# A change to a kernel

A Trainium2 kernel in Tile for eight cores. Each change is traced through the code before it is run; then its result is given, and at the end why.

## The inputs

From the reference program:

~~~python
D_MODEL = 2048
BATCH = 1
SEQ = 256
DEPTH = 2
CHUNK = 64
N_EVEN = (DEPTH + 1) // 2
N_ODD = DEPTH // 2
D_A = D_MODEL // 2
A_HEADS = 8
A_HEAD_DIM = D_A // A_HEADS
CONV_W = 4
LRU_C = 8.0
D_B = D_MODEL // 2
B_GROUPS = 8
B_GROUP_DIM = D_B // B_GROUPS
B_BLOCK = 128
C_HEADS = 8
C_HEAD_DIM = (D_MODEL // 2) // C_HEADS
D_C = C_HEADS * C_HEAD_DIM
SB_QBLOCK = 128
D_D = D_MODEL // 2
POOL_WINDOWS = (2, 4, 8, 16)
D_GROUPS = len(POOL_WINDOWS)
D_GROUP_DIM = D_D // D_GROUPS
D_FF = -(-8 * D_MODEL // (3 * 256)) * 256
ALPHA = (2 * DEPTH) ** 0.25
BETA = (8 * DEPTH) ** -0.25
EPS = 1e-5
kernel_name = "hybrid_rglru_gmlp_stickbreak_pool_deepnorm"
_first_inputs = setup_float32
_narrow_inputs = setup_float32
~~~

The reference program's inputs, by name, type and shape, before any split over the cores:

~~~text
x: bfloat16 [1, 256, 2048]
c: bfloat16 [1, 2048]
ada_w: bfloat16 [2, 2048, 12288]
ada_b: bfloat16 [2, 12288]
norm_g: bfloat16 [2, 2, 2048]
norm_b: bfloat16 [2, 2, 2048]
ffn_w_gate: bfloat16 [2, 2048, 5632]
ffn_w_up: bfloat16 [2, 2048, 5632]
ffn_w_down: bfloat16 [2, 5632, 2048]
ab_w_in: bfloat16 [1, 2048, 4096]
ab_conv_w: bfloat16 [1, 4, 1024]
ab_conv_b: bfloat16 [1, 1024]
ab_w_r: bfloat16 [1, 8, 128, 128]
ab_b_r: bfloat16 [1, 8, 128]
ab_w_i: bfloat16 [1, 8, 128, 128]
ab_b_i: bfloat16 [1, 8, 128]
ab_lambda: bfloat16 [1, 1024]
ab_vnorm_g: bfloat16 [1, 1024]
ab_vnorm_b: bfloat16 [1, 1024]
ab_w_s: bfloat16 [1, 8, 128, 128]
ab_b_s: bfloat16 [1, 8, 128]
ab_w_out: bfloat16 [1, 2048, 2048]
cd_w_in: bfloat16 [1, 2048, 4096]
cd_w_pool: bfloat16 [1, 4, 256, 256]
cd_pool_scale: bfloat16 [1, 1024]
cd_w_out: bfloat16 [1, 2048, 2048]
~~~

## The kernel

This version passes the check below. Parts that the changes do not touch are left out, as marked.

~~~python
from concourse import mybir
import concourse.bass as bass
from concourse.masks import make_identity
BF = mybir.dt.bfloat16
F32 = mybir.dt.float32
ACT = mybir.ActivationFunctionType
OP = mybir.AluOpType
AX = mybir.AxisListType
ALL = ("core_a", "core_b", "hbm")
G8 = [list(range(8))]
H_Y0, H_R0, H_A0, H_A1, H_R1, H_Y1, H_R2 = 14, 20, 58, 65, 67, 81, 91
ALPHA = 4 ** 0.25
EPS = 1e-5
def input_shard_spec():
    return {
        "ffn_w_gate": (None, None, ALL),
        "ffn_w_up": (None, None, ALL),
        "ffn_w_down": (None, ALL, None),
        "ab_w_in": (None, ALL, None),
        "ab_w_out": (None, None, ALL),
        "cd_w_out": (None, None, ALL),
        "ab_w_r": (None, ALL, None, None),
        "ab_w_i": (None, ALL, None, None),
        "ab_b_r": (None, ALL, None),
        "ab_b_i": (None, ALL, None),
        "ab_lambda": (None, ALL),
        "ab_conv_w": (None, None, ALL),
        "ab_conv_b": (None, ALL),
        "ab_vnorm_g": (None, ALL),
        "ab_vnorm_b": (None, ALL),
        "ab_w_s": (None, ALL, None, None),
        "ab_b_s": (None, ALL, None),
        "norm_g": (None, None, ALL),
        "norm_b": (None, None, ALL),
    }
R_VG, R_VB, R_BS = 0, 32, 64
R_ADA, R_NG, R_NB, R_PS, R_CW, R_BR, R_BI, R_LAM, R_CB = 1, 33, 41, 65, 73, 77, 78, 79, 80
def kernel(tc, ins, outs):
    nc = tc.nc
    pid = nc.partition_id()
    with (
# ... lines 42 to 44 left out
        tc.sbuf_pool(name="scr", bufs=2) as sp,
        tc.psum_pool(name="mm", bufs=6) as pm,
        tc.psum_pool(name="aux", bufs=2) as pa,
        tc.manual_schedule(engines={mybir.EngineType.SP, mybir.EngineType.PE, mybir.EngineType.DVE, mybir.EngineType.Activation}),
    ):
        body(tc, nc, pid, ins, outs[0], cp, wp, ap, sp, pm, pa)
def body(tc, nc, pid, ins, out, cp, wp, ap, sp, pm, pa):
    V, S, T, P, SY = nc.vector, nc.scalar, nc.tensor, nc.gpsimd, nc.sync
    def mm():
        return pm.tile([128, 512], F32, name="mm")
    def aux(dt=F32):
        return pa.tile([128, 512 if dt == F32 else 1024], dt, name="aux", tag="aux")
    hist = []
    small = []
    held = []
    def load(dst, src):
        i = SY.dma_start(out=dst, in_=src)
        if len(hist) > 2 and small:
            SY.dma_start(out=small[0][0], in_=small[0][1])
            small.pop(0)
        n = 1
        for d in dst.shape:
            n *= d
        keep = 8 if len(hist) <= 20 else 3 if n > 170000 else 4
        if len(hist) >= keep:
            tc.add_manual_dep(
                i.ins, hist[-keep].ins.name,
                mybir.DependencyInfo(mybir.DependencyClass.Sync, mybir.DependencyReason.DATA),
                reason="keep few loads in flight")
        if held:
            tc.add_manual_dep(
                i.ins, held.pop().ins.name,
                mybir.DependencyInfo(mybir.DependencyClass.Sync, mybir.DependencyReason.DATA),
                reason="let an exchange go first")
        hist.append(i)
    W = {}
    QORD = (3, 0, 1, 2)
    def load_ada(l, t):
        v = ins["ada_w"][l].rearrange("(p k) (t n) -> p k t n", p=128, t=6)
        W["ada", l, t] = ts = []
        for h in range(2):
            t_ = wp.tile([128, 8, 256], BF, name="ada", bufs=6)
            ts.append(t_)
            for j in range(2):
                load(t_[:, 4 * j:4 * j + 4, :], v[:, 8 * h + 4 * j:8 * h + 4 * j + 4, t, bass.ds(pid * 256, 256)])
                yield
    def load_wout(l, name):
        v = ins[name][0].rearrange("(k p) n -> p k n", p=128)
        W["wout", l] = ts = []
        for h in range(4):
            t_ = wp.tile([128, 4, 256], BF, name="wout", bufs=4)
            ts.append(t_)
            load(t_[:], v[:, 4 * h:4 * h + 4, :])
            yield
    def load_gu(l):
        W["gu", l] = res = []
        for a, (c0, n) in enumerate(((0, 384), (384, 320))):
            res.append([[], []])
            for c in range(4):
                for h, nm in enumerate(("ffn_w_gate", "ffn_w_up")):
                    t_ = wp.tile([128, 4, n], BF, name=f"gu{a}", bufs=8)
                    res[-1][h].append(t_)
                    load(t_[:], ins[nm][l].rearrange("(k p) n -> p k n", p=128)[:, 4 * c:4 * c + 4, c0:c0 + n])
                    yield
    wd5 = wp.tile([128, 2048], BF, name="wd5")
    def load_wd(l):
        W["wd", l] = ws = []
        for k in range(6):
            n = 128 if k < 5 else 64
            t_ = wp.tile([128, 2048], BF, name="wd", bufs=5) if k < 5 else wd5
            ws.append(t_)
            for h in range(2):
                load(t_[0:n, h * 1024:(h + 1) * 1024], ins["ffn_w_down"][l][k * 128:k * 128 + n, h * 1024:(h + 1) * 1024])
                yield
    def load_win0():
        W["win", 0] = t_ = wp.tile([128, 2, 4096], BF, name="win")
        v = ins["ab_w_in"][0].rearrange("(k p) n -> p k n", p=128)
        for q in QORD:
            for h in range(2):
                c0 = q * 1024 + h * 512
                load(t_[:, :, c0:c0 + 512], v[:, :, c0:c0 + 512])
                yield
    def load_win1():
        W["win", 1] = t_ = wp.tile([128, 16, 512], BF, name="win1", tag="win")
        v = ins["cd_w_in"][0].rearrange("(k p) (t n) -> p k t n", p=128, t=4)
        for q in (1, 0, 2, 3):
            for h in range(4):
                load(t_[:, 4 * h:4 * h + 4, q * 128:(q + 1) * 128], v[:, 4 * h:4 * h + 4, q, bass.ds(pid * 128, 128)])
                yield
    def load_wpool():
        W["wpool"] = t_ = ap.tile([128, 4, 2, 256], BF, name="wpool", tag="wp", bufs=1)
        load(t_[:], ins["cd_w_pool"][0].rearrange("g (a p) e -> p g a e", p=128))
        yield
# ... lines 138 to 160 left out
    def pump(upto, hold=None):
        while count[0] < upto:
            next(stream, None)
            count[0] += 1
        if hold is not None and count[0] == upto:
            held.append(hold)
    idf = cp.tile([128, 128], F32, name="idf")
    make_identity(nc, idf[:])
    cc16 = cp.tile([128, 16], BF, name="cc16")
    S.dma_start(out=cc16[:], in_=ins["c"][0].rearrange("(p k) -> p k", p=128))
    xo = cp.tile([128, 2, 256], BF, name="xo")
    S.dma_start(out=xo[:], in_=ins["x"][0].rearrange("(t p) d -> p t d", p=128)[:, :, bass.ds(pid * 256, 256)])
    lamc = cp.tile([128, 1], BF, name="lamc")
    S.dma_start(out=lamc[:], in_=ins["ab_lambda"].rearrange("a p -> p a"))
    rowsa = cp.tile([128, 128], BF, name="rowsa")
    V.memset(rowsa[:], 0.0)
    rows = cp.tile([128, 128], BF, name="rows")
# ... lines 178 to 180 left out
        S.dma_start(out=rowsa[12 * j:12 * j + 12, :], in_=adab[:, bass.ds(pid * 256 + j * 128, 128)])
    wri = cp.tile([128, 2, 128], BF, name="wri")
    wsr = cp.tile([128, 128], BF, name="wsr")
    small.extend((
        (rows[R_VG:R_VG + 1, :], ins["ab_vnorm_g"][:, :]),
        (rows[R_VB:R_VB + 1, :], ins["ab_vnorm_b"][:, :]),
# ... lines 187 to 192 left out
        (rows[R_BI:R_BI + 1, :], ins["ab_b_i"][0]),
        (rows[R_CB:R_CB + 1, :], ins["ab_conv_b"][:, :]),
        (wri[:, 0, :], ins["ab_w_r"][0, 0]),
        (wri[:, 1, :], ins["ab_w_i"][0, 0]),
        (wsr[:], ins["ab_w_s"][0, 0]),
    ))
    pump(16)
    win0 = W["win", 0]
    zs = [wp.tile([128, 8, 256], BF, name="zs", tag="wd", bufs=5) for _ in range(4)]
    idb = cp.tile([128, 128], BF, name="idb")
    V.tensor_copy(out=idb[:], in_=idf[:])
    th = sp.tile([128, 16], F32, name="thc", bufs=1)
    S.activation(out=th[:], in_=cc16[:], func=ACT.Tanh, scale=0.5)
    V.tensor_scalar(out=th[:], in0=th[:], scalar1=0.5, scalar2=0.5, op0=OP.mult, op1=OP.add)
    csil = cp.tile([128, 16], BF, name="csil")
    V.tensor_tensor(out=csil[:], in0=th[:], in1=cc16[:], op=OP.mult)
    la = cp.tile([128, 1], F32, name="la")
    S.activation(out=la[:], in_=lamc[:], func=ACT.Softplus, scale=-1.0)
    onf = cp.tile([128, 128], F32, name="onf")
    V.memset(onf[:], 1.0)
    warm = cp.tile([128, 1], F32, name="warm")
    S.activation(out=warm[:], in_=onf[:, 0:1], func=ACT.Gelu_apprx_tanh)
    onb = cp.tile([128, 1], BF, name="onb")
    V.memset(onb[:], 1.0)
    nhalf = cp.tile([128, 2], F32, name="nhalf")
    V.memset(nhalf[:], -0.5)
    px = aux(BF)
    for j in range(2):
        for t in range(2):
            T.transpose(px[:, j * 256 + t * 128: j * 256 + t * 128 + 128], xo[:, t, j * 128:(j + 1) * 128], idb[:])
    ax = ap.tile([128, 2, 256], F32, name="ax", bufs=1)
    V.tensor_scalar(out=ax[:].rearrange("p a b -> p (a b)"), in0=px[:, 0:512], scalar1=ALPHA, scalar2=None, op0=OP.mult)
    adav = cp.tile([128, 2, 6, 2], F32, name="adav")
    def ada(l, t):
        aw = W["ada", l, t]
        pz = aux()
        r0 = 6 * l + t
        T.matmul(pz[:, 0:2], lhsT=rowsa[:], rhs=idb[:, r0:r0 + 13:12], start=True, stop=True)
        for k in range(16):
            for j in range(2):
                T.matmul(pz[:, j:j + 1], lhsT=aw[k // 8][:, k % 8, j * 128:(j + 1) * 128], rhs=csil[:, k:k + 1],
                         start=False, stop=True, skip_group_check=True)
        V.tensor_copy(out=adav[:, l, t, :], in_=pz[:, 0:2])
    def ng(l, s):
        return con["vecs"][:, R_NG + 4 * l + 2 * s:R_NG + 4 * l + 2 * s + 2]
    def nb(l, s):
        return con["vecs"][:, R_NB + 4 * l + 2 * s:R_NB + 4 * l + 2 * s + 2]
    def make_G(l, s):
        la_, t0 = (l, 3) if s == 0 else (l + 1, 0)
        gv = cp.tile([128, 3, 2], F32, name=f"gv{l}{s}")
        V.scalar_tensor_tensor(out=gv[:, 0, :], in0=adav[:, la_, t0 + 1, :], scalar=1.0, in1=ng(l, s), op0=OP.add, op1=OP.mult)
        V.scalar_tensor_tensor(out=gv[:, 1, :], in0=adav[:, la_, t0 + 1, :], scalar=1.0, in1=nb(l, s), op0=OP.add, op1=OP.mult)
        V.tensor_tensor(out=gv[:, 1, :], in0=gv[:, 1, :], in1=adav[:, la_, t0, :], op=OP.add)
        V.tensor_scalar(out=gv[:, 2, :], in0=gv[:, 0, :], scalar1=-1.0, scalar2=None, op0=OP.mult)
        return gv
    def gate1p(l, t):
        g = cp.tile([128, 2], F32, name=f"g1p{l}{t}")
        V.tensor_scalar(out=g[:], in0=adav[:, l, t, :], scalar1=1.0, scalar2=None, op0=OP.add)
        return g
    con, res = {}, {}
    def consts1():
        pv = aux(BF)
        T.transpose(pv[:, 0:128], rows[:], idb[:])
        vecs = cp.tile([128, 128], F32, name="vecs")
        V.tensor_copy(out=vecs[:], in_=pv[:, 0:128])
        pbc = aux()
        for i, r in enumerate((R_VG, R_VB, R_BS)):
            T.matmul(pbc[:, i * 128:(i + 1) * 128], lhsT=idb[:, r:r + 1].broadcast_to([128, 128]), rhs=rows[:], start=True, stop=True)
        vgb = cp.tile([128, 2, 128], BF, name="vgb")
        V.tensor_copy(out=vgb[:].rearrange("p a b -> p (a b)"), in_=pbc[:, 0:256])
        bsb = cp.tile([128, 128], F32, name="bsb")
        V.tensor_copy(out=bsb[:], in_=pbc[:, 256:384])
        pw = aux(BF)
        T.transpose(pw[:, 0:128], wsr[:], idb[:])
        wst = cp.tile([128, 128], BF, name="wst")
        V.tensor_copy(out=wst[:], in_=pw[:, 0:128])
        V.memset(wst[64:128, 0:64], 0.0)
        con.update(vecs=vecs, vgb=vgb, bsb=bsb, wst=wst)
    def consts2():
        vecs = con["vecs"]
        Kp = cp.tile([128, 2], F32, name="Kp")
        V.tensor_scalar(out=Kp[:, 0:1], in0=la[:], scalar1=4.0, scalar2=None, op0=OP.mult)
        V.tensor_scalar(out=Kp[:, 1:2], in0=la[:], scalar1=-4.0, scalar2=None, op0=OP.mult)
        hb = cp.tile([128, 2], F32, name="hb")
        V.tensor_scalar(out=hb[:], in0=vecs[:, R_BR:R_BR + 2], scalar1=0.5, scalar2=None, op0=OP.mult)
        cdg = cp.tile([128, 4, 128], BF, name="cdg")
        for j in range(4):
            V.tensor_scalar(out=cdg[:, j, :], in0=idb[:], scalar1=vecs[:, R_CW + j:R_CW + j + 1], scalar2=None, op0=OP.mult)
        ngb = cp.tile([128, 2, 8], F32, name="ngb")
        V.tensor_scalar(out=ngb[:, 0, :], in0=vecs[:, R_NG:R_NG + 8], scalar1=ALPHA, scalar2=None, op0=OP.mult)
        V.tensor_scalar(out=ngb[:, 1, :], in0=vecs[:, R_NB:R_NB + 8], scalar1=ALPHA, scalar2=None, op0=OP.mult)
        con.update(Kp=Kp, hb=hb, cdg=cdg, ngb=ngb)
    ada(0, 0)
    ada(0, 1)
    sc1 = cp.tile([128, 2], F32, name="sc1")
    V.tensor_scalar(out=sc1[:], in0=adav[:, 0, 1, :], scalar1=1.0, scalar2=None, op0=OP.add)
    hT = ap.tile([128, 2, 256], BF, name="hT", tag="mb", bufs=1)
    for j in range(2):
        V.tensor_scalar(out=hT[:, j, :], in0=px[:, j * 256:(j + 1) * 256], scalar1=sc1[:, j:j + 1],
                        scalar2=adav[:, 0, 0, j:j + 1], op0=OP.mult, op1=OP.add)
    zr = [ap.tile([128, 2, 8, 256], BF, name="zr", tag="ev8", bufs=4) for _ in range(2)]
    mneg = cp.tile([128, 3, 128], BF, name="mneg")
    P.memset(mneg[:], 0.0)
    for b in (0, 2):
        P.affine_select(out=mneg[:, b, :], in_=mneg[:, b, :], pattern=[[1, 128]], compare_op=OP.is_gt, fill=-1e30,
                        base=0, channel_multiplier=-1)
    nu = cp.tile([128, 2, 128], F32, name="nu")
    P.memset(nu[:], -(128.0 ** 0.5))
    P.affine_select(out=nu[:, 0, :], in_=nu[:, 0, :], pattern=[[-1, 128]], compare_op=OP.is_ge, fill=0.0,
                    base=0, channel_multiplier=1)
    act5 = cp.tile([128, 256], BF, name="act5")
    P.memset(act5[64:128, :], 0.0)
    P.memset(wd5[64:128, :], 0.0)
    def stats_finish(rcv, n):
        tot = sp.tile([128, 4], F32, name="tot")
        V.tensor_reduce(out=tot[:], in_=rcv[:].rearrange("p r s -> p s r"), axis=AX.X, op=OP.add)
        mrs = sp.tile([128, 6], F32, name="mrs", bufs=2)
        V.tensor_scalar(out=mrs[:, 0:4], in0=tot[:], scalar1=1.0 / n, scalar2=None, op0=OP.mult)
        m2 = sp.tile([128, 2], F32, name="m2")
        V.tensor_tensor(out=m2[:], in0=mrs[:, 0:2], in1=mrs[:, 0:2], op=OP.mult)
        V.tensor_tensor(out=m2[:], in0=mrs[:, 2:4], in1=m2[:], op=OP.subtract)
        V.tensor_scalar(out=m2[:], in0=m2[:], scalar1=0.0, scalar2=EPS, op0=OP.max, op1=OP.add)
        P.tensor_tensor(out=mrs[:, 4:6], in0=m2[:], in1=nhalf[:], op=OP.pow)
        return mrs
    def residual_bufs():
        rcv = ap.tile([128, 2, 8, 258], BF, name="rcv", tag="ev8", bufs=4)
        ste = ap.tile([128, 8, 4], F32, name="ste", bufs=2)
        return rcv, ste
    def residual_norm(cc, sems, prs, ax, g1p, gvf, rcv, ste, hold):
        r = ap.tile([128, 2, 256], F32, name="r", bufs=1)
        snd = ap.tile([128, 2, 258], BF, name="snd", bufs=2)
        rb = ap.tile([128, 2, 2, 256], BF, name="rbf", bufs=1)
        for j in range(2):
            V.scalar_tensor_tensor(out=r[:, j, :], in0=prs(j), scalar=g1p[:, j:j + 1], in1=ax[:, j, :], op0=OP.mult, op1=OP.add)
            if j == 0:
                gv = gvf()
                for i, c in ((0, 2), (1, 1)):
                    V.tensor_copy(out=snd[:, :, 256 + i], in_=gv[:, c, :])
            S.activation(out=snd[:, j, 0:256], in_=r[:, j, :], func=ACT.Copy, scale=gv[:, 0, j:j + 1])
            i_ = cc.remote_dma_broadcast_einops(rcv[:, j], snd[:, j], remote_sem=sems[j], repeat="R p f -> S p R f")
            cc.wait_inc(sems[j], i_, acquire=[rcv[:, j]])
        e = stats_send(cc, sems[2], r, rb, ste)
        pump(16 + hold, e)
        return r
    def stats_send(cc, sem, r, rb, ste):
        st = ap.tile([128, 4], F32, name="st", bufs=2)
        pst = aux()
        for j in range(2):
            V.tensor_copy(out=rb[:, 0, j, :], in_=r[:, j, :])
# ... lines 342 to 351 left out
    def stats_bcast(ste):
        mrs = res["mrs"] = stats_finish(ste, 2048)
        mb = ap.tile([128, 2, 256], F32, name="mb", tag="mb", bufs=1)
        for q in range(2):
            pb = aux()
            for t in range(2):
                T.matmul(pb[:, t * 128:(t + 1) * 128], lhsT=mrs[:, 4 * q + t:4 * q + t + 1].broadcast_to([128, 128]), rhs=idf[:], start=True, stop=True)
            if q == 0:
                V.tensor_copy(out=mb[:, 0, :], in_=pb[:, 0:256])
            else:
                S.activation(out=mb[:, 1, :], in_=pb[:, 0:256], func=ACT.Copy)
        return mb
    def next_ax(r, mb, l, s, eng=V):
        ax = ap.tile([128, 2, 256], F32, name="ax", bufs=1)
        eng.tensor_tensor(out=ax[:], in0=r[:], in1=mb[:, 0:1, :].broadcast_to([128, 2, 256]), op=OP.subtract)
        eng.tensor_tensor(out=ax[:], in0=ax[:], in1=mb[:, 1:2, :].broadcast_to([128, 2, 256]), op=OP.mult)
        for j in range(2):
            c = 4 * l + 2 * s + j
            eng.tensor_scalar(out=ax[:, j, :], in0=ax[:, j, :], scalar1=ngb[:, 0, c:c + 1], scalar2=ngb[:, 1, c:c + 1],
                            op0=OP.mult, op1=OP.add)
        return ax
    def ln_tile(ps, mb, a=0, b=128, shift=0, eng=None):
        z1 = sp.tile([128, 256], F32, name="z1", bufs=2)
        V.scalar_tensor_tensor(out=z1[a:b, :], in0=mb[a:b, 0, :], scalar=ps[a:b, 256:257], in1=ps[a:b, 0:256], op0=OP.mult, op1=OP.add)
        z2 = sp.tile([128, 256], F32, name="z2", bufs=2)
        (eng or V).tensor_tensor(out=z2[a - shift:b - shift, :], in0=z1[a:b, :], in1=mb[a:b, 1, :], op=OP.mult)
        return z2
    def warmup(n):
        pt = aux()
        for _ in range(n):
            T.matmul(pt[:], lhsT=idb[:], rhs=con["cdg"][:].rearrange("p a b -> p (a b)"), start=True, stop=True)
    def half_k(pt, w, rcv, j):
        for R in range(8):
            T.matmul(pt[:, 0:258], lhsT=w(2 * R + j), rhs=rcv[:, j, R, :], start=(j == 0 and R == 0), stop=(j == 1 and R == 7))
    def ffn_hidden(rcv, ste, gu):
        act = ap.tile([128, 5, 256], BF, name="act", bufs=1)
        gl = ap.tile([128, 16, 128], BF, name="gl", tag="gl", bufs=1)
        def wsl(h, m):
            return lambda k: gu[m // 3][h][k // 4][:, k % 4, (m % 3) * 128:(m % 3) * 128 + 128]
        def epilogue(m, pg, pu, mb):
            bc = sp.tile([128, 2], F32, name="bc", bufs=3)
            S.activation(out=bc[:, 0:1], in_=pg[:, 257:258], func=ACT.Copy)
            S.activation(out=bc[:, 1:2], in_=pu[:, 257:258], func=ACT.Copy)
            zu = ln_tile(pu, mb, eng=P)
            zg = ln_tile(pg, mb)
            sg = sp.tile([128, 256], F32, name="sg", bufs=1)
            S.activation(out=sg[:], in_=zg[:], func=ACT.Silu, bias=bc[:, 0:1])
            V.scalar_tensor_tensor(out=act[:, m, :], in0=zu[:], scalar=bc[:, 1:2], in1=sg[:], op0=OP.add, op1=OP.mult)
        first = [mm() for _ in range(6)]
        for n, (c, j) in enumerate(((0, 0), (1, 0), (0, 1), (1, 1), (2, 0), (2, 1), (3, 0), (3, 1))):
            if c == 3 and j == 1:
                continue
            for i in range(6):
                w = wsl(i % 2, i // 2)
                ks = (4 * c + j, 4 * c + 2 + j) if c < 3 else (12, 14, 13, 15)
                for k in ks:
                    T.matmul(first[i][:, 0:258], lhsT=w(k), rhs=rcv[:, k % 2, k // 2, :], start=k == 0, stop=k == 15)
# ... lines 409 to 415 left out
        for m in range(3, 5):
            pts = [mm(), mm()]
            for h in range(2):
                for j in range(2):
                    half_k(pts[h], wsl(h, m), rcv, j)
            epilogue(m, pts[0], pts[1], mb)
        pt = mm()
        for j in range(2):
            half_k(pt, lambda k: gl[:, k, :], rcv, j)
        bc = sp.tile([128, 2], F32, name="bc", bufs=3)
        S.activation(out=bc[0:64, 0:1], in_=pt[0:64, 257:258], func=ACT.Copy)
        S.activation(out=bc[0:64, 1:2], in_=pt[64:128, 257:258], func=ACT.Copy)
        zg = ln_tile(pt, mb, 0, 64)
        sg = sp.tile([128, 256], F32, name="sg", bufs=1)
        S.activation(out=sg[0:64, :], in_=zg[0:64, :], func=ACT.Silu, bias=bc[0:64, 0:1])
        zu = ln_tile(pt, mb, 64, 128, 64)
        V.scalar_tensor_tensor(out=act5[0:64, :], in0=zu[0:64, :], scalar=bc[0:64, 1:2], in1=sg[0:64, :], op0=OP.add, op1=OP.mult)
        return act, mb
    def ffn_bufs():
        snd2 = ap.tile([128, 2, 8, 256], BF, name="snd2", tag="ev8", bufs=4)
        rc2 = ap.tile([128, 2, 8, 256], BF, name="rc2", tag="ev8", bufs=4)
        return snd2, rc2
    def ffn_down(cc, sems, act, wd, snd2, rc2, gap, mid, holds=(None, None)):
        def part(pd, dt_, ks):
            for k in ks:
                T.matmul(pd[:, 0:256], lhsT=wd[k][:, dt_ * 128:(dt_ + 1) * 128], rhs=act[:, k, :] if k < 5 else act5[:],
                         start=k == 0, stop=k == 5)
        def evac(pd, j, s_):
            if s_ % 2 == 0:
                return V.tensor_copy(out=snd2[:, j, s_, :], in_=pd[:, 0:256])
            return S.activation(out=snd2[:, j, s_, :], in_=pd[:, 0:256], func=ACT.Copy)
        for j in range(2):
            s0 = 0
            if j == 0:
# ... lines 450 to 454 left out
                for s_ in range(s0):
                    part(pds[s_], 2 * s_, (5,))
                    evac(pds[s_], 0, s_)
            for s_ in range(s0, 8):
                pd = mm()
                part(pd, 2 * s_ + j, range(6))
                e = evac(pd, j, s_)
            if holds[j]:
                pump(16 + holds[j], e)
            i_ = cc.remote_dma_broadcast_einops(rc2[:, j], snd2[:, j], remote_sem=sems[j], rearrange="R p S f -> S p R f")
            cc.wait_inc(sems[j], i_, acquire=[rc2[:, j]])
            if j == 0:
                mid()
        def prs(j):
            pr = mm()
            for R in range(8):
                T.matmul(pr[:, 0:256], lhsT=idb[:], rhs=rc2[:, j, R, :], start=R == 0, stop=R == 7)
            return pr[:, 0:256]
        return prs
    def out_proj(yev, qs, wks, late=lambda: None):
        pts = [mm(), mm()]
        for i, q in enumerate(qs):
            for j in range(2):
                if i == 1 and j == 1:
                    late()
                for R in range(8):
                    T.matmul(pts[j][:, 0:256], lhsT=wks(q, R, j), rhs=yev[q][:, R, :], start=i == 0 and R == 0, stop=i == 1 and R == 7)
        return lambda j: pts[j][:, 0:256]
    def zin(i):
        return zr[i // 2][:, i % 2]
    vse = ap.tile([128, 8, 4], F32, name="vse")
    ycol = ap.tile([128, 2, 256], BF, name="ycol", bufs=2)
    yev = [ap.tile([128, 8, 256], BF, name="yev0", tag=g, bufs=1) for g in ("gl", "wp")]
    rcv, ste = residual_bufs()
    with tc.collective(replica_groups=G8, shared_outs=[zr[0][:], zr[1][:], vse[:], yev[0][:], yev[1][:], rcv[:], ste[:]], sems=8) as cc:
        for i, q in enumerate(QORD):
            a, b = i // 2, i % 2
            for s2 in range(4):
                ps = mm()
                for h in range(2):
                    c0 = q * 1024 + (2 * s2 + h) * 128
# ... lines 496 to 498 left out
                if s2 % 2 == 0:
                    V.tensor_copy(out=dst, in_=ps[:])
                else:
                    e = S.activation(out=dst, in_=ps[:], func=ACT.Copy)
            if i:
                pump(15 + i, e)
            i_ = cc.remote_dma_broadcast_einops(zr[a][:, b], zs[i][:], remote_sem=cc.sems[min(i, 2)], rearrange="R p S f -> S p R f")
            if i < 2:
                cc.wait_inc(cc.sems[i], i_, acquire=[zr[a][:, b]])
            elif i == 3:
                cc.wait_inc(cc.sems[2], 2 * i_, acquire=[zr[a][:]])
            if i == 1:
                consts1()
            if i == 2:
                consts2()
        vecs, vgb, bsb, wst, Kp, hb, cdg, ngb = (con[n] for n in ("vecs", "vgb", "bsb", "wst", "Kp", "hb", "cdg", "ngb"))
        pvb = mm()
        for t in range(2):
            for R in range(8):
                T.matmul(pvb[:, t * 128:(t + 1) * 128], lhsT=zin(0)[:, R, t * 128:(t + 1) * 128], rhs=idb[:], start=R == 0, stop=R == 7)
        vg = ap.tile([128, 2, 128], F32, name="vg")
        vst = ap.tile([128, 4], F32, name="vst")
        for t in range(2):
            S.activation(out=vg[:, t, :], in_=pvb[:, t * 128:(t + 1) * 128], func=ACT.Gelu_apprx_tanh, accum_out=vst[:, t:t + 1])
        for t in range(2):
            vsq = sp.tile([128, 128], F32, name="vsq", bufs=1)
            e = V.scalar_tensor_tensor(out=vsq[:], in0=vg[:, t, :], scalar=1.0, in1=vg[:, t, :], op0=OP.mult, op1=OP.mult,
                                       accum_out=vst[:, 2 + t:3 + t])
        pump(16 + 3, e)
        i_ = cc.remote_dma_broadcast_einops(vse[:], vst[:], remote_sem=cc.sems[3], repeat="R p f -> S p R f")
        cc.wait_inc(cc.sems[3], i_, acquire=[vse[:]])
        pxa = mm()
        for R in range(8):
            T.matmul(pxa[:, 0:256], lhsT=idb[:], rhs=zin(1)[:, R, :], start=R == 0, stop=R == 7)
        xap = ap.tile([128, 260], BF, name="xap", tag="mg")
        V.memset(xap[:, 0:4], 0.0)
        V.tensor_copy(out=xap[:, 4:260], in_=pxa[:, 0:256])
        pcv = aux()
        for j in range(4):
            T.matmul(pcv[:, 0:256], lhsT=cdg[:, j, :], rhs=xap[:, 1 + j:257 + j], start=j == 0, stop=j == 3)
        xc = ap.tile([128, 256], BF, name="xc")
        V.tensor_scalar(out=xc[:], in0=pcv[:, 0:256], scalar1=vecs[:, R_CB:R_CB + 1], scalar2=None, op0=OP.add)
        pri = aux()
        for q in range(2):
            T.matmul(pri[:, q * 256:(q + 1) * 256], lhsT=wri[:, q, :], rhs=xc[:], start=True, stop=True)
        tri = ap.tile([128, 2, 256], F32, name="tri", tag="ma")
        for q in range(2):
            S.activation(out=tri[:, q, :], in_=pri[:, q * 256:(q + 1) * 256], func=ACT.Tanh, scale=0.5, bias=hb[:, q:q + 1])
        Tt = ap.tile([128, 256], F32, name="Tt", tag="mc")
        S.activation(out=Tt[:], in_=tri[:, 0, :], func=ACT.Tanh, scale=Kp[:, 0:1], bias=Kp[:, 0:1])
        ix = sp.tile([128, 256], F32, name="ix", bufs=1)
        V.scalar_tensor_tensor(out=ix[:], in0=tri[:, 1, :], scalar=1.0, in1=xc[:], op0=OP.add, op1=OP.mult)
        pga, pub = mm(), mm()
        for i, pt in ((2, pga), (3, pub)):
            for R in range(8):
                T.matmul(pt[:, 0:256], lhsT=idb[:], rhs=zin(i)[:, R, :], start=R == 0, stop=R == 7)
        gga = ap.tile([128, 256], F32, name="gga", tag="md")
        S.activation(out=gga[:], in_=pga[:, 0:256], func=ACT.Gelu_apprx_tanh)
        gub = ap.tile([128, 256], F32, name="gub", tag="me")
        S.activation(out=gub[:], in_=pub[:, 0:256], func=ACT.Gelu_apprx_tanh)
        av = sp.tile([128, 256], F32, name="av", bufs=1)
        S.activation(out=av[:], in_=tri[:, 0, :], func=ACT.Exp, scale=Kp[:, 1:2], bias=Kp[:, 1:2])
        mrs = stats_finish(vse, 1024)
        vn = ap.tile([128, 2, 128], BF, name="vn")
        for t in range(2):
            V.tensor_scalar(out=vn[:, t, :], in0=vg[:, t, :], scalar1=mrs[:, t:t + 1], scalar2=mrs[:, 4 + t:5 + t],
                            op0=OP.subtract, op1=OP.mult)
        V.tensor_tensor(out=vn[:], in0=vn[:], in1=vgb[:, 0:1, :].broadcast_to([128, 2, 128]), op=OP.mult)
        V.tensor_tensor(out=vn[:], in0=vn[:], in1=vgb[:, 1:2, :].broadcast_to([128, 2, 128]), op=OP.add)
        qd = sp.tile([128, 256], F32, name="qd", bufs=1)
        V.tensor_tensor(out=qd[:], in0=av[:], in1=av[:], op=OP.mult)
        V.scalar_tensor_tensor(out=qd[:], in0=qd[:], scalar=1.0, in1=Tt[:], op0=OP.add, op1=OP.mult)
        S.activation(out=qd[:], in_=qd[:], func=ACT.Sqrt, scale=0.25)
        psv = aux()
        for t in range(2):
            T.matmul(psv[:, t * 128:(t + 1) * 128], lhsT=vn[:, t, :], rhs=wst[:], start=True, stop=True)
        V.tensor_tensor(out=ix[:], in0=ix[:], in1=qd[:], op=OP.mult)
        hs = sp.tile([128, 256], F32, name="hs", bufs=1)
        V.tensor_tensor_scan(out=hs[:], data0=av[:], data1=ix[:], initial=0.0, op0=OP.mult, op1=OP.add)
        V.tensor_tensor(out=ycol[:, 0, :], in0=hs[:], in1=gga[:], op=OP.mult)
        sv = sp.tile([128, 2, 128], F32, name="sv", tag="qd", bufs=1)
        V.tensor_tensor(out=sv[:], in0=psv[:, 0:256].rearrange("p (a b) -> p a b", a=2),
                        in1=bsb[:].unsqueeze(1).broadcast_to([128, 2, 128]), op=OP.add)
        e = V.tensor_tensor(out=ycol[:, 1, :], in0=sv[:].rearrange("p a b -> p (a b)"), in1=gub[:], op=OP.mult)
        pump(16 + H_Y0, e)
        for q in (0, 1):
            i_ = cc.remote_dma_broadcast_einops(yev[q][:], ycol[:, q, :], remote_sem=cc.sems[4], repeat="R p f -> S p R f")
        cc.wait_inc(cc.sems[4], 2 * i_, acquire=[yev[0][:], yev[1][:]])
        pump(16 + 16)
        ada(0, 2)
        ada(0, 3)
        g1p = gate1p(0, 2)
        warmup(3)
        gs = []
        def late0():
            ada(0, 4)
            gs.append(make_G(0, 0))
        prs = out_proj(yev, (0, 1), lambda q, R, j: W["wout", 0][2 * q + R // 4][:, R % 4, j * 128:(j + 1) * 128], late0)
        r = residual_norm(cc, cc.sems[5:8], prs, ax, g1p, lambda: gs[0], rcv, ste, H_R0)
    wtab = cp.tile([128, 8], F32, name="wtab")
    for g in range(4):
        P.memset(wtab[:, 2 * g:2 * g + 2], float(2 << g))
    wsel = cp.tile([128, 1], F32, name="wsel")
    V.tensor_copy(out=wsel[:], in_=wtab[:, bass.ds(pid, 1)])
    tms = sp.tile([128, 256], F32, name="tms", tag="z1", bufs=2)
    P.iota(tms[:], pattern=[[1, 256]], base=0, channel_multiplier=-1, allow_small_or_imprecise_dtypes=True)
    icn = sp.tile([128, 256], F32, name="icn", tag="z2", bufs=2)
    P.iota(icn[:], pattern=[[1, 256]], base=1, channel_multiplier=0, allow_small_or_imprecise_dtypes=True)
    V.tensor_scalar(out=icn[:], in0=icn[:], scalar1=wsel[:, 0:1], scalar2=None, op0=OP.min)
    V.reciprocal(out=icn[:], in_=icn[:])
    bge = sp.tile([128, 256], F32, name="bge", tag="z2", bufs=2)
    V.tensor_scalar(out=bge[:], in0=tms[:], scalar1=0.0, scalar2=None, op0=OP.is_ge)
    V.scalar_tensor_tensor(out=bge[:], in0=tms[:], scalar=wsel[:, 0:1], in1=bge[:], op0=OP.is_lt, op1=OP.mult)
    band = cp.tile([128, 384], BF, name="band")
    bnf = sp.tile([128, 256], F32, name="bnf", tag="z1", bufs=2)
    V.tensor_tensor(out=bnf[:], in0=bge[:], in1=icn[:], op=OP.mult)
    V.tensor_tensor(out=band[:, 0:128], in0=bnf[:, 0:128], in1=idf[:], op=OP.subtract)
    V.tensor_copy(out=band[:, 128:256], in_=bnf[:, 128:256])
    V.tensor_tensor(out=bnf[:, 0:128], in0=bge[:, 0:128], in1=icn[:, 128:256], op=OP.mult)
    V.tensor_tensor(out=band[:, 256:384], in0=bnf[:, 0:128], in1=idf[:], op=OP.subtract)
# ... lines 619 to 621 left out
    def gap0():
        ada(0, 5)
        res["g1p"] = gate1p(0, 5)
    def between0():
        res["ax"] = next_ax(r, mb, 0, 0)
    def g01():
        ada(1, 0)
        ada(1, 1)
        return make_G(0, 1)
    wf = ap.tile([128, 8, 256], BF, name="wf", tag="gl", bufs=1)
    wgt = {}
    def fold_t(g):
        wgt[g] = sp.tile([128, 2, 2, 128], BF, name="wgt", bufs=2)
        pt = aux(BF)
        for e in range(2):
            for a in range(2):
                T.transpose(pt[:, e * 256 + a * 128:e * 256 + a * 128 + 128], W["wpool"][:, g, a, e * 128:(e + 1) * 128], idb[:])
        for e in range(2):
            V.tensor_scalar(out=wgt[g][:, e].rearrange("p a b -> p (a b)"), in0=pt[:, e * 256:(e + 1) * 256],
                            scalar1=vecs[:, R_PS + 2 * g + e:R_PS + 2 * g + e + 1], scalar2=None, op0=OP.mult)
    def fold_m(g):
        pt = mm()
        for a in range(2):
            for e in range(2):
                T.matmul(pt[:, a * 256:(a + 1) * 256], lhsT=wgt[g][:, e, a, :], rhs=W["wout", 1][2 + g // 2][:, (2 * g + e) % 4, :], start=e == 0, stop=e == 1)
        S.activation(out=wf[:, 2 * g:2 * g + 2, :].rearrange("p a b -> p (a b)"), in_=pt[:], func=ACT.Copy)
    def fold(gs):
        pump(16 + 77)
        fold_t(gs[0])
        for g in gs:
            if g < gs[-1]:
                fold_t(g + 1)
            fold_m(g)
    pump(16 + 56)
    rcv, ste = residual_bufs()
    with tc.collective(replica_groups=G8, shared_outs=[rc2[:], rcv[:], ste[:]], sems=5) as cc:
        prs = ffn_down(cc, cc.sems[0:2], act, W["wd", 0], snd2, rc2, gap0, between0, (H_A0, H_A1))
        r = residual_norm(cc, cc.sems[2:5], prs, res["ax"], res["g1p"], g01, rcv, ste, H_R1)
    pump(16 + 77)
    def zw(q):
        return lambda k: W["win", 1][:, k, q * 128:(q + 1) * 128]
    rcv0, ste0 = rcv, ste
    ycol = ap.tile([128, 2, 256], BF, name="ycol", bufs=2)
    yev = ap.tile([128, 2, 8, 256], BF, name="yev", tag="ev8", bufs=4)
    rcv, ste = residual_bufs()
    with tc.collective(replica_groups=G8, shared_outs=[yev[:], rcv[:], ste[:]], sems=5) as cc:
        zz = mm()
        T.matmul(zz[:, 0:384], lhsT=idb[:], rhs=mneg[:].rearrange("p a b -> p (a b)"), start=True, stop=True)
        pk, pq, pvv, pp = mm(), mm(), mm(), mm()
        warm = sp.tile([128, 1], F32, name="warm", bufs=1)
        S.activation(out=warm[:], in_=onf[:, 0:1], func=ACT.Softplus)
        for j in range(2):
            half_k(pk, zw(1), rcv0, j)
            half_k(pq, zw(0), rcv0, j)
        bkq = sp.tile([128, 2], F32, name="bc", bufs=3)
        for i, pt in ((0, pk), (1, pq)):
            S.activation(out=bkq[:, i:i + 1], in_=pt[:, 257:258], func=ACT.Copy)
        mb = stats_bcast(ste0)
        sc = 128 ** -0.5
        z1s = [sp.tile([128, 256], F32, name="z1", bufs=2) for _ in range(2)]
        for i, pt in ((0, pk), (1, pq)):
            V.scalar_tensor_tensor(out=z1s[i][:], in0=mb[:, 0, :], scalar=pt[:, 256:257], in1=pt[:, 0:256], op0=OP.mult, op1=OP.add)
        kqT = ap.tile([128, 2, 256], BF, name="kqT")
        for i in range(2):
            z2 = sp.tile([128, 256], F32, name="z2", bufs=2)
# ... lines 687 to 690 left out
        def finish(ps, name):
            z = ln_tile(ps, mb)
            o = ap.tile([128, 256], BF, name=name)
            V.tensor_scalar(out=o[:], in0=z[:], scalar1=ps[:, 257:258], scalar2=None, op0=OP.add)
            return o
        pvt = ap.tile([128, 2, 2, 128], BF, name="pvt")
        def to_tok(i, src):
            ptr = aux(BF)
            for t in range(2):
                T.transpose(ptr[:, t * 128:t * 128 + 128], src[:, t * 128:(t + 1) * 128], idb[:])
            V.tensor_copy(out=pvt[:, i].rearrange("p b c -> p (b c)"), in_=ptr[:, 0:256])
        T.matmul(zz[:, 0:256], lhsT=kqT[:, 0, 0:128], rhs=kqT[:, 1, :], start=False, stop=True, skip_group_check=True)
        T.matmul(zz[:, 256:384], lhsT=kqT[:, 0, 128:256], rhs=kqT[:, 1, 128:256], start=False, stop=True, skip_group_check=True)
        spm = ap.tile([128, 384], F32, name="spm")
        S.activation(out=spm[:], in_=zz[:, 0:384], func=ACT.Softplus, scale=sc)
# ... lines 706 to 710 left out
        wT = ap.tile([128, 384], BF, name="wT", tag="me")
        S.activation(out=wT[:], in_=zz[:, 0:384], func=ACT.Exp, scale=sc)
# ... lines 713 to 719 left out
        S.activation(out=ycol[:, 0, :], in_=pav[:, 0:256], func=ACT.Copy)
        i_ = cc.remote_dma_broadcast_einops(yev[:, 0], ycol[:, 0, :], remote_sem=cc.sems[0], repeat="R p f -> S p R f")
        cc.wait_inc(cc.sems[0], i_, acquire=[yev[:, 0]])
        to_tok(0, pT)
        ppl = mm()
# ... lines 725 to 729 left out
        i_ = cc.remote_dma_broadcast_einops(yev[:, 1], ycol[:, 1, :], remote_sem=cc.sems[1], repeat="R p f -> S p R f")
        cc.wait_inc(cc.sems[1], i_, acquire=[yev[:, 1]])
        pump(16 + 89)
        fold((0, 1, 2, 3))
        ax = next_ax(r, mb, 0, 1, P)
        ada(1, 2)
        g1p = gate1p(1, 2)
        prs = out_proj([yev[:, 0], yev[:, 1]], (0, 1), lambda q, R, j: wf[:, R, j * 128:(j + 1) * 128] if q else W["wout", 1][R // 4][:, R % 4, j * 128:(j + 1) * 128])
        def g10():
            ada(1, 3)
            ada(1, 4)
            return make_G(1, 0)
# ... lines 742 to 744 left out
    for nm_, c0, f, tags in (("na", 4, ALPHA, ("av", "ix")), ("gb", 6, 1.0, ("hs", "qd"))):
# ... lines 746 to 748 left out
        res[nm_] = tl = [sp.tile([128, 256], F32, name=nm_, tag=g, bufs=1) for g in tags]
# ... lines 750 to 755 left out
    res["rt"] = ap.tile([128, 2, 256], F32, name="axt", tag="rbf", bufs=1)
    S.activation(out=res["rt"][:].rearrange("p a b -> p (a b)"), in_=pax[:], func=ACT.Copy)
    warmup(3)
    act, mb = ffn_hidden(rcv, ste, W["gu", 1])
    def gap1():
        ada(1, 5)
        g1p = gate1p(1, 5)
        pgr = aux()
        for j in range(2):
            T.matmul(pgr[:, j * 128:(j + 1) * 128], lhsT=g1p[:, j:j + 1].broadcast_to([128, 128]), rhs=idf[:], start=True, stop=True)
        gr = ap.tile([128, 256], F32, name="gr", tag="mc")
        S.activation(out=gr[:], in_=pgr[:, 0:256], func=ACT.Copy)
        res["gr"] = gr
    def between1():
        axt, na, mrs = res["rt"], res["na"], res["mrs"]
        for t in range(2):
            P.tensor_scalar(out=axt[:, t, :], in0=axt[:, t, :], scalar1=mrs[:, t:t + 1], scalar2=mrs[:, 4 + t:5 + t], op0=OP.subtract, op1=OP.mult)
        for i, op in ((0, OP.mult), (1, OP.add)):
            P.tensor_tensor(out=axt[:], in0=axt[:], in1=na[i][:].unsqueeze(1).broadcast_to([128, 2, 256]), op=op)
        res["axt"] = axt
    ste = ap.tile([128, 8, 4], F32, name="ste", bufs=2)
    oev = ap.tile([128, 2, 8, 256], BF, name="oev", tag="ev8", bufs=4)
    with tc.collective(replica_groups=G8, shared_outs=[rc2[:], ste[:], oev[:]], sems=5) as cc:
        ffn_down(cc, cc.sems[0:2], act, W["wd", 1], snd2, rc2, gap1, between1)
        gb, axt, gr = res["gb"], res["axt"], res["gr"]
        st = ap.tile([128, 8], F32, name="st8", bufs=1)
        rt = ap.tile([128, 2, 256], F32, name="rt", tag="r", bufs=1)
        rg = ap.tile([128, 2, 256], F32, name="rg", tag="mb", bufs=1)
        for j in range(2):
            po = mm()
            jj = slice(j * 128, j * 128 + 128)
            for t in range(2):
                for R in range(8):
                    T.matmul(po[:, t * 128:(t + 1) * 128], lhsT=rc2[:, j, R, t * 128:(t + 1) * 128], rhs=idb[:], start=R == 0, stop=R == 7)
                x1 = sp.tile([128, 128], F32, name="x1", tag="z1", bufs=2)
# ... lines 791 to 793 left out
                sq = sp.tile([128, 128], F32, name="sq", tag="z2", bufs=2)
                S.activation(out=sq[:], in_=rt[:, t, jj], func=ACT.Square, accum_out=st[:, 4 + 2 * j + t:5 + 2 * j + t])
        st4 = ap.tile([128, 4], F32, name="st", bufs=2)
        V.tensor_tensor(out=st4[:].rearrange("p (q t) -> p q t", q=2), in0=st[:].rearrange("p (q j t) -> p q j t", q=2, j=2)[:, :, 0, :],
                        in1=st[:].rearrange("p (q j t) -> p q j t", q=2, j=2)[:, :, 1, :], op=OP.add)
# ... lines 799 to 804 left out
        nm = sp.tile([128, 2], F32, name="nm")
        V.scalar_tensor_tensor(out=nm[:], in0=mrs[:, 0:2], scalar=-1.0, in1=mrs[:, 4:6], op0=OP.mult, op1=OP.mult)
        ot = ap.tile([128, 2, 256], BF, name="ot", tag="me")
        for t in range(2):
            z1 = sp.tile([128, 256], F32, name="z1", bufs=2)
# ... lines 810 to 816 left out
~~~

## The check

Each version is built for the chip and then run in the instruction-level simulator with its race detector on. The run must end, and the outputs must be finite and agree with the reference within bounds. A version can fail by a data race, a semaphore race, a deadlock, NaN or inf, wrong values, a read of memory that it has not written, or a refusal by the build. The simulator fills memory that was never written with NaN and refuses most reads of bytes that still belong to an earlier tile. Tile gives a tile its slot at its first write; tiles of one tag take their slots in the order in which the code first writes them, while other ready work may be reordered; a deadlock over slots is found when the kernel is built.

## Change 1, to the kernel above

~~~diff
--- before.py
+++ after.py
@@ -8,7 +8,7 @@
 AX = mybir.AxisListType
 ALL = ("core_a", "core_b", "hbm")
 G8 = [list(range(8))]
-H_Y0, H_R0, H_A0, H_A1, H_R1, H_Y1, H_R2 = 14, 20, 58, 65, 67, 81, 91
+H_Y0, H_R0, H_A0, H_A1, H_R1, H_Y1, H_R2 = 11, 17, 57, 64, 67, 83, 93
 ALPHA = 4 ** 0.25
 EPS = 1e-5
 def input_shard_spec():
@@ -55,12 +55,11 @@
     def aux(dt=F32):
         return pa.tile([128, 512 if dt == F32 else 1024], dt, name="aux", tag="aux")
     hist = []
-    small = []
-    held = []
+    small, held = [], []
     def load(dst, src):
         i = SY.dma_start(out=dst, in_=src)
-        if len(hist) > 2 and small:
-            SY.dma_start(out=small[0][0], in_=small[0][1])
+        for d_, s_ in small[:2] if len(hist) > 1 else ():
+            SY.dma_start(out=d_, in_=s_)
             small.pop(0)
         n = 1
         for d in dst.shape:
@@ -196,6 +195,9 @@
         (wri[:, 1, :], ins["ab_w_i"][0, 0]),
         (wsr[:], ins["ab_w_s"][0, 0]),
     ))
+    for _ in range(5):
+        d_, s_ = small.pop(0)
+        S.dma_start(out=d_, in_=s_)
     pump(16)
     win0 = W["win", 0]
     zs = [wp.tile([128, 8, 256], BF, name="zs", tag="wd", bufs=5) for _ in range(4)]
@@ -223,7 +225,7 @@
     ax = ap.tile([128, 2, 256], F32, name="ax", bufs=1)
     V.tensor_scalar(out=ax[:].rearrange("p a b -> p (a b)"), in0=px[:, 0:512], scalar1=ALPHA, scalar2=None, op0=OP.mult)
     adav = cp.tile([128, 2, 6, 2], F32, name="adav")
-    def ada(l, t):
+    def ada(l, t, fill=0):
         aw = W["ada", l, t]
         pz = aux()
         r0 = 6 * l + t
@@ -232,7 +234,13 @@
             for j in range(2):
                 T.matmul(pz[:, j:j + 1], lhsT=aw[k // 8][:, k % 8, j * 128:(j + 1) * 128], rhs=csil[:, k:k + 1],
                          start=False, stop=True, skip_group_check=True)
+            if k in (7, 11) and fill:
+                warmup(fill)
         V.tensor_copy(out=adav[:, l, t, :], in_=pz[:, 0:2])
+    def warmup(n):
+        pt = aux()
+        for _ in range(n):
+            T.matmul(pt[:], lhsT=idb[:], rhs=con["cdg"][:].rearrange("p a b -> p (a b)"), start=True, stop=True)
     def ng(l, s):
         return con["vecs"][:, R_NG + 4 * l + 2 * s:R_NG + 4 * l + 2 * s + 2]
     def nb(l, s):
@@ -283,13 +291,16 @@
         V.tensor_scalar(out=ngb[:, 1, :], in0=vecs[:, R_NB:R_NB + 8], scalar1=ALPHA, scalar2=None, op0=OP.mult)
         con.update(Kp=Kp, hb=hb, cdg=cdg, ngb=ngb)
     ada(0, 0)
-    ada(0, 1)
+    consts1()
+    consts2()
+    ada(0, 1, 1)
     sc1 = cp.tile([128, 2], F32, name="sc1")
     V.tensor_scalar(out=sc1[:], in0=adav[:, 0, 1, :], scalar1=1.0, scalar2=None, op0=OP.add)
     hT = ap.tile([128, 2, 256], BF, name="hT", tag="mb", bufs=1)
     for j in range(2):
         V.tensor_scalar(out=hT[:, j, :], in0=px[:, j * 256:(j + 1) * 256], scalar1=sc1[:, j:j + 1],
                         scalar2=adav[:, 0, 0, j:j + 1], op0=OP.mult, op1=OP.add)
+    warmup(2)
     zr = [ap.tile([128, 2, 8, 256], BF, name="zr", tag="ev8", bufs=4) for _ in range(2)]
     mneg = cp.tile([128, 3, 128], BF, name="mneg")
     P.memset(mneg[:], 0.0)
@@ -376,10 +387,6 @@
         z2 = sp.tile([128, 256], F32, name="z2", bufs=2)
         (eng or V).tensor_tensor(out=z2[a - shift:b - shift, :], in0=z1[a:b, :], in1=mb[a:b, 1, :], op=OP.mult)
         return z2
-    def warmup(n):
-        pt = aux()
-        for _ in range(n):
-            T.matmul(pt[:], lhsT=idb[:], rhs=con["cdg"][:].rearrange("p a b -> p (a b)"), start=True, stop=True)
     def half_k(pt, w, rcv, j):
         for R in range(8):
             T.matmul(pt[:, 0:258], lhsT=w(2 * R + j), rhs=rcv[:, j, R, :], start=(j == 0 and R == 0), stop=(j == 1 and R == 7))
@@ -507,10 +514,6 @@
                 cc.wait_inc(cc.sems[i], i_, acquire=[zr[a][:, b]])
             elif i == 3:
                 cc.wait_inc(cc.sems[2], 2 * i_, acquire=[zr[a][:]])
-            if i == 1:
-                consts1()
-            if i == 2:
-                consts2()
         vecs, vgb, bsb, wst, Kp, hb, cdg, ngb = (con[n] for n in ("vecs", "vgb", "bsb", "wst", "Kp", "hb", "cdg", "ngb"))
         pvb = mm()
         for t in range(2):
@@ -527,6 +530,7 @@
         pump(16 + 3, e)
         i_ = cc.remote_dma_broadcast_einops(vse[:], vst[:], remote_sem=cc.sems[3], repeat="R p f -> S p R f")
         cc.wait_inc(cc.sems[3], i_, acquire=[vse[:]])
+        S.activation(out=warm[:], in_=onf[:, 0:1], func=ACT.Exp)
         pxa = mm()
         for R in range(8):
             T.matmul(pxa[:, 0:256], lhsT=idb[:], rhs=zin(1)[:, R, :], start=R == 0, stop=R == 7)
@@ -548,16 +552,20 @@
         S.activation(out=Tt[:], in_=tri[:, 0, :], func=ACT.Tanh, scale=Kp[:, 0:1], bias=Kp[:, 0:1])
         ix = sp.tile([128, 256], F32, name="ix", bufs=1)
         V.scalar_tensor_tensor(out=ix[:], in0=tri[:, 1, :], scalar=1.0, in1=xc[:], op0=OP.add, op1=OP.mult)
+        av = sp.tile([128, 256], F32, name="av", bufs=1)
+        S.activation(out=av[:], in_=tri[:, 0, :], func=ACT.Exp, scale=Kp[:, 1:2], bias=Kp[:, 1:2])
+        qd = sp.tile([128, 256], F32, name="qd", bufs=1)
+        V.tensor_tensor(out=qd[:], in0=av[:], in1=av[:], op=OP.mult)
+        V.scalar_tensor_tensor(out=qd[:], in0=qd[:], scalar=1.0, in1=Tt[:], op0=OP.add, op1=OP.mult)
+        S.activation(out=qd[:], in_=qd[:], func=ACT.Sqrt, scale=0.25)
         pga, pub = mm(), mm()
-        for i, pt in ((2, pga), (3, pub)):
+        for i, pt in ((3, pub), (2, pga)):
             for R in range(8):
                 T.matmul(pt[:, 0:256], lhsT=idb[:], rhs=zin(i)[:, R, :], start=R == 0, stop=R == 7)
+        gub = ap.tile([128, 256], F32, name="gub", tag="me")
+        S.activation(out=gub[:], in_=pub[:, 0:256], func=ACT.Gelu_apprx_tanh)
         gga = ap.tile([128, 256], F32, name="gga", tag="md")
         S.activation(out=gga[:], in_=pga[:, 0:256], func=ACT.Gelu_apprx_tanh)
-        gub = ap.tile([128, 256], F32, name="gub", tag="me")
-        S.activation(out=gub[:], in_=pub[:, 0:256], func=ACT.Gelu_apprx_tanh)
-        av = sp.tile([128, 256], F32, name="av", bufs=1)
-        S.activation(out=av[:], in_=tri[:, 0, :], func=ACT.Exp, scale=Kp[:, 1:2], bias=Kp[:, 1:2])
         mrs = stats_finish(vse, 1024)
         vn = ap.tile([128, 2, 128], BF, name="vn")
         for t in range(2):
@@ -565,35 +573,31 @@
                             op0=OP.subtract, op1=OP.mult)
         V.tensor_tensor(out=vn[:], in0=vn[:], in1=vgb[:, 0:1, :].broadcast_to([128, 2, 128]), op=OP.mult)
         V.tensor_tensor(out=vn[:], in0=vn[:], in1=vgb[:, 1:2, :].broadcast_to([128, 2, 128]), op=OP.add)
-        qd = sp.tile([128, 256], F32, name="qd", bufs=1)
-        V.tensor_tensor(out=qd[:], in0=av[:], in1=av[:], op=OP.mult)
-        V.scalar_tensor_tensor(out=qd[:], in0=qd[:], scalar=1.0, in1=Tt[:], op0=OP.add, op1=OP.mult)
-        S.activation(out=qd[:], in_=qd[:], func=ACT.Sqrt, scale=0.25)
-        psv = aux()
-        for t in range(2):
-            T.matmul(psv[:, t * 128:(t + 1) * 128], lhsT=vn[:, t, :], rhs=wst[:], start=True, stop=True)
         V.tensor_tensor(out=ix[:], in0=ix[:], in1=qd[:], op=OP.mult)
         hs = sp.tile([128, 256], F32, name="hs", bufs=1)
         V.tensor_tensor_scan(out=hs[:], data0=av[:], data1=ix[:], initial=0.0, op0=OP.mult, op1=OP.add)
-        V.tensor_tensor(out=ycol[:, 0, :], in0=hs[:], in1=gga[:], op=OP.mult)
+        psv = aux()
+        for t in range(2):
+            T.matmul(psv[:, t * 128:(t + 1) * 128], lhsT=vn[:, t, :], rhs=wst[:], start=True, stop=True)
         sv = sp.tile([128, 2, 128], F32, name="sv", tag="qd", bufs=1)
         V.tensor_tensor(out=sv[:], in0=psv[:, 0:256].rearrange("p (a b) -> p a b", a=2),
                         in1=bsb[:].unsqueeze(1).broadcast_to([128, 2, 128]), op=OP.add)
-        e = V.tensor_tensor(out=ycol[:, 1, :], in0=sv[:].rearrange("p a b -> p (a b)"), in1=gub[:], op=OP.mult)
+        V.tensor_tensor(out=ycol[:, 1, :], in0=sv[:].rearrange("p a b -> p (a b)"), in1=gub[:], op=OP.mult)
+        e = V.tensor_tensor(out=ycol[:, 0, :], in0=hs[:], in1=gga[:], op=OP.mult)
         pump(16 + H_Y0, e)
-        for q in (0, 1):
+        for q in (1, 0):
             i_ = cc.remote_dma_broadcast_einops(yev[q][:], ycol[:, q, :], remote_sem=cc.sems[4], repeat="R p f -> S p R f")
         cc.wait_inc(cc.sems[4], 2 * i_, acquire=[yev[0][:], yev[1][:]])
         pump(16 + 16)
+        warmup(6)
         ada(0, 2)
+        g1p = gate1p(0, 2)
         ada(0, 3)
-        g1p = gate1p(0, 2)
-        warmup(3)
         gs = []
         def late0():
             ada(0, 4)
             gs.append(make_G(0, 0))
-        prs = out_proj(yev, (0, 1), lambda q, R, j: W["wout", 0][2 * q + R // 4][:, R % 4, j * 128:(j + 1) * 128], late0)
+        prs = out_proj(yev, (1, 0), lambda q, R, j: W["wout", 0][2 * q + R // 4][:, R % 4, j * 128:(j + 1) * 128], late0)
         r = residual_norm(cc, cc.sems[5:8], prs, ax, g1p, lambda: gs[0], rcv, ste, H_R0)
     wtab = cp.tile([128, 8], F32, name="wtab")
     for g in range(4):
@@ -627,6 +631,7 @@
     def g01():
         ada(1, 0)
         ada(1, 1)
+        warmup(2)
         return make_G(0, 1)
     wf = ap.tile([128, 8, 256], BF, name="wf", tag="gl", bufs=1)
     wgt = {}
~~~

### Trace

1. Hunks in diff order.
 - `H_*`: pump targets move, `H_Y0` 14→11, `H_R0` 20→17, `H_A0` 58→57, `H_A1` 65→64, `H_Y1` 81→83, `H_R2` 91→93.
 - `load`: up to two `small` DMAs per load, from the third load on.
 - Five `small` entries go out on the ACT queue before `pump(16)`.
 - `ada(l, t, fill=0)`: at k = 7 and 11 it may call `warmup(fill)`; `warmup` moves up. Tag `aux`, PSUM.
 - `consts1()`, `consts2()` move to just after `ada(0, 0)`; `ada(0, 1, 1)`; `warmup(2)` after `hT`.
 - `warmup` leaves its old place; the two calls leave the first collective.
 - `S.activation(out=warm[:], ...Exp)` is added.
 - `av`, `qd` move up; `pub`/`gub` precede `pga`/`gga`; `psv` follows `hs`.
 - `ycol` halves, the two sends and `out_proj` go in order 1, 0; `warmup(6)` replaces `warmup(3)`; `gate1p` moves.
 - `g01` gains `warmup(2)`.

2. `load`. The loop source parses as `(small[:2] if len(hist) > 1 else ())`. The slice is a copy, so `small.pop(0)` inside cannot disturb it. `hist.append(i)` comes last, so load number i (from 0) sees length i; loads 2 to 15 of `pump(16)` could carry 28 small DMAs, if each stream step makes one load (the stream is left out). The list shows 7 entries plus lines 187 to 192; after five pops at most about 8 remain, and four loads carry them. All `rows`, `wri` and `wsr` writes therefore precede `consts1()` in code order, and Tile orders the DMA writes against the transposes that read them.

3. Names in the moved calls. `ada` calls `warmup`, defined after it in `body` but before the call `ada(0, 1, 1)`; `fill` is 0 in `ada(0, 0)`. `warmup` reads `con["cdg"]`, set by `con.update(Kp=Kp, hb=hb, cdg=cdg, ngb=ngb)` in `consts2`, already run. `consts2` reads `la`, `idb` and `con["vecs"]`, all written above. `mm` and `aux` are separate pools. The warmup matmul has a [128,128] bf16 stationary and 512 bf16 moving columns into 512 fp32, one 2 KiB bank, a legal size by the Trainium skill's PSUM page. No unbound name or illegal operand arises here.

4. How many `aux` slots are there? `tc.psum_pool(name="aux", bufs=2)` with `tag="aux"` for every call gives two slots of one bank. Walking the first tiles:
 - `px = aux(BF)`: written by four transposes, read by `ax`, and read again by the `hT` loop, `in0=px[:, j * 256:(j + 1) * 256]`. It holds one slot until `hT`.
 - `ada(0, 0)`: `pz` takes the second; its copy into `adav` releases it.
 - `consts1`: `pv` takes it, the `vecs` copy releases it; `pbc` takes it, the `vgb` and `bsb` copies release it; `pw` takes it, the `wst` copy releases it. Each release depends only on work ahead of it.
 - `ada(0, 1, 1)`: `pz` takes it at the first matmul, `start=True`.
 Would a fixed rotation be a problem? In the earlier version the second `pz` came while `px` was live, and its copy fed `hT`, so fixed rotation would have blocked that passing code; slots come from whichever is free. The consts moves alone are carried by one circulating slot.

5. Now k = 7 of `ada(0, 1, 1)`. `if k in (7, 11) and fill: warmup(fill)` makes a third tile, `pt = aux()`, and its first write is `T.matmul(pt[:], ...)`. Who holds the slots then?
 - Slot of `pz`: the matmuls for k = 8 to 15 still write it and `V.tensor_copy(out=adav[:, l, t, :], in_=pz[:, 0:2])` reads it after those. It cannot be released yet.
 - Slot of `px`: it waits for the `hT` instructions. These read `sc1[:, j:j + 1]`, and `sc1` is computed from `adav[:, 0, 1, :]`, which that same `pz` copy writes.
 Both releases therefore lie behind matmuls k = 8 to 15.

6. Could those matmuls pass the warmup matmul? `tc.manual_schedule(engines={..., mybir.EngineType.PE, ...})` names PE, so the scheduler keeps the code's order on it, and the k = 8 matmuls follow the warmup. On the chip the Trainium skill's tensor-engine page says MATMULs start and complete in program order, with only LDWEIGHTS pulled ahead. So the warmup matmul waits for a slot, k = 8 waits behind the warmup, the copy waits for k = 15, and `sc1`, `hT` and the release of `px` wait for the copy. The cycle closes with no outside event able to break it.

7. Could `px` be freed another way? Its reads are `ax` and both `hT` trips (j = 0 and 1); both trips need `sc1`, so neither can precede the copy. Could `pt` share another pool? `aux` calls `pa.tile` only. Could the empty `mm` slots help? They belong to `pm`, six other buffers. At k = 11 the same situation would repeat. Part of `kernel` is left out (lines 42 to 44), but the `aux` pool's line is printed.

8. The remaining places.
 - `warmup(2)` after `hT`: `px` and `pz` are both released by then, so it needs nothing pending on PE.
 - `S.activation(out=warm[:], ...Exp)` writes a live `cp` tile from `onf`; nothing reads `warm`.
 - `qd` at its new place reads `av` and `Tt`, both written above. `sv`, same tag with one buffer, is first written after `ix*qd`, the last reader of `qd`.
 - `ycol` halves: each send reads its own `ycol[:, q, :]`; both raise `cc.sems[4]`, and `cc.wait_inc(cc.sems[4], 2 * i_, ...)` waits for the sum, which no order changes.
 - `out_proj(yev, (1, 0), ...)`: `start=i == 0 and R == 0` still opens each `pts[j]` once, and the weights are indexed by q, so the sum is the same.
 - `g01`: `pt` follows both `ada` copies, and the live sums in `residual_norm` are in `mm`.
 - `H_*`: targets stay increasing (27, 32, 33, 72, 73, 80, 83, 93, 99, 105, 109). Which load each count reaches rests on the left-out stream, so whether `ada(1, 0)` at count 80 finds its tiles is not decided here.

9. Weighing. The constants, the `small` queue, the reordered sends and the projection close. The `fill` warmup inside `ada(0, 1, 1)` needs a third `aux` bank while `px` and `pz` hold the only two, and both releases lie behind it on the in-order PE queue. This holds on every schedule and comes before any output, so a slot deadlock, found at the build, is forecast as the first failure.

Verdict before the run: it deadlocks (chance of passing: 3 in 100).

### Result

The version deadlocked.

~~~text
concourse.bass_interp.DeadlockException: Deadlock detected!
Tile aux_287 (needed by I-288, InstMatmult from kernel.py::243) is waiting for a slot of tag 'aux' (without tag= or offset=, a tile's tag is its name) of pool 'aux' (bufs=2); all of that tag's slots are held by aux_196, aux_269.
If the tiles on a line above must be live at the same time, raise bufs= for their tag or give some of them another tag.
Core 0, ins I-289, InstMatmult from kernel.py::235 deadlocked waiting for instruction I-288, InstMatmult from kernel.py::243 to start in instruction I-289
Core 0, ins I-290, InstMatmult from kernel.py::235 deadlocked waiting for instruction I-289, InstMatmult from kernel.py::235 to start in instruction I-290
Core 0, ins I-291, InstMatmult from kernel.py::235 deadlocked waiting for instruction I-289, InstMatmult from kernel.py::235 to start in instruction I-291
Core 0, ins I-294, InstMatmult from kernel.py::235 deadlocked waiting for instruction I-292, InstMatmult from kernels/tile_own_e
~~~

## Trying a fix

Steps 5 and 6 found this: tile aux_287, first written by I-288 (line 243, the warmup matmul), lacks a slot, aux_196 and aux_269 being `px` and `pz`; I-289 (line 235) queues behind it. The fill needs a bank outside `aux`; `mm` has six idle.

~~~diff
--- before.py
+++ after.py
@@ -236,8 +236,8 @@
                          start=False, stop=True, skip_group_check=True)
             if k in (7, 11) and fill:
-                warmup(fill)
+                warmup(fill, mm)
         V.tensor_copy(out=adav[:, l, t, :], in_=pz[:, 0:2])
-    def warmup(n):
-        pt = aux()
+    def warmup(n, bank=aux):
+        pt = bank()
         for _ in range(n):
             T.matmul(pt[:], lhsT=idb[:], rhs=con["cdg"][:].rearrange("p a b -> p (a b)"), start=True, stop=True)
~~~

Both fills take `mm` tiles, none of which is live yet, so k = 8 to 15, the copy and `hT` can follow. `mm` stays at six buffers; a fill tile has no reader and frees after its matmul. Other warmups keep `aux`, where no live pair waits on them. The remaining risk is a fault that the deadlock hid, chiefly the moved pump targets over the left-out stream; the printed load counts suggest that every weight is still requested before its reader. Chance of passing: 88 in 100.

The patched version passed the check.

The run confirms that a fill bank outside `aux` removes the slot wait; the patched version was not run on a chip. The patch cures the fault and keeps both fills, at the cost of a passing use of `mm` buffers. The forecast's load counts rested partly on the left-out stream; the pass supports them only for this whole version, since no run tested the moved pump targets alone. The printed code shows no other place to mend.

## Why change 1 failed

The rule is in the code: two `aux` slots, three tiles live at once, and PE kept in code order by `manual_schedule`. A tile that finds every slot of its tag held, and whose first write stands, on an engine kept in code order, ahead of an instruction that each release needs, can never get one. Before the change, `ada(0, 1)` needed only `px` and `pz`, nothing took a slot between the first matmul of `pz` and its copy, and `warmup(3)` came after `px` was dead.

On a chip. The build stops while the instructions are being ordered, so no program exists and nothing reaches a chip.

The trace in hindsight. Steps 4 to 6 decided it, and they hold. The message shows the slot wait, its two holders and the matmuls queued behind it; none of its printed lines names the copy or `hT`, so that half of the chain rests on the code and on the repair. Step 2's claim that all small DMAs precede `consts1()` rested on the left-out stream and list lines. The patched version keeps every other edit, so the moved constants, the reordered sends, `sv` after `qd` and the pump target whose loads step 8 left undecided pass the check together, though no run tested any of them alone.

To carry over. When a helper that allocates a tile is called while other tiles of its tag are live, as in the middle of an accumulation, count those tiles. If they hold every slot, at least one of them must have a release that needs nothing behind the new instruction on an engine kept in code order.
